# A change to a kernel

A Trainium2 kernel in Tile. Each change is traced through the code before it is run; then its result is given, and at the end why.

## The inputs

From the reference program:

~~~python
D_MODEL = 1024
BATCH = 1
SEQ = 512
DEPTH = 1
HEAD_DIM = 64
FOX_HEADS = 8
NSA_HEADS = 8
NSA_KV_HEADS = 2
CMP_BLOCK = 32
CMP_STRIDE = 16
CMP_HIDDEN = 256
SLC_BLOCK = 64
SLC_TOPK = 16
WINDOW = 512
Q_BLOCK = 128
N_GROUPS = 4
EXPERTS_PER_GROUP = 4
N_EXPERTS = N_GROUPS * EXPERTS_PER_GROUP
TOP_K_IN_GROUP = 2
D_EXPERT = 512
RMS_EPS = 1e-6
NEG_INF = -1e30
FORCE_SCORE = 1e4
FOX_W = FOX_HEADS * HEAD_DIM
NSA_W = NSA_HEADS * HEAD_DIM
NSA_KV_W = NSA_KV_HEADS * HEAD_DIM
IN_COLS = (FOX_W, FOX_W, FOX_W, FOX_HEADS,
           NSA_W, NSA_KV_W, NSA_KV_W, NSA_KV_W, NSA_KV_W, NSA_KV_W, NSA_KV_W, 3 * NSA_HEADS,
           D_MODEL, D_MODEL)
D_IN = sum(IN_COLS)
A_HEADS = 8
A_HEAD_DIM = 64
A_WIDTH = A_HEADS * A_HEAD_DIM
DECAY_LORA = 64
ICLR_LORA = 64
DECAY_SCALE = 0.6065306597
GN_EPS = 64e-5
B_HEADS = 8
QK_NOPE_DIM = 64
QK_ROPE_DIM = 32
V_HEAD_DIM = 64
Q_LORA_RANK = 256
KV_LORA_RANK = 128
B_WIDTH = B_HEADS * V_HEAD_DIM
ROPE_THETA = 10000.0
NORM_EPS = 1e-6
def setup_inputs(seed=0):
    out = dict(first_inputs(seed))
    for name, value in second_inputs(seed + 1).items():
        if name != "x":
            out[name + "_2"] = value
    return out
def setup_inputs(seed=0):
    import zlib
    import numpy as np
    out = dict(_drawn_inputs(seed))
    spreads = {}
    factors = {'fox_q_g': 6.794,
     'fox_k_g': 3.632,
     'nsa_q_g': 7.496,
     'nsa_k_g': 5.155,
     'b_router': 8.0,
     'b_gate_2': 23.002,
     'k_k_2': 47.704,
     'gn_bias_2': 57.281,
     'g_q_2': 8.0,
     'g_kv_2': 6.847,
     'w0_2': 3.307,
     'w_decay_up_2': 5.807,
     'w_iclr_up_2': 2.775,
     'k_a_2': 8.0,
     'gn_gain_2': 8.0}
    for name, (base, spread) in spreads.items():
        noise = np.random.default_rng([zlib.crc32(name.encode()), seed]).standard_normal(out[name].shape)
        drawn = base * np.exp(spread * noise) if base else spread * noise
        out[name] = __import__('jax').numpy.asarray(drawn.astype(out[name].dtype))
    for name, factor in factors.items():
        out[name] = (out[name] * factor).astype(out[name].dtype)
    return out
~~~

## The kernel

This version passes the check below. Parts that the changes do not touch are left out, as marked.

~~~python
import math
from contextlib import ExitStack
import numpy as np
import concourse.bass as bass
import concourse.tile as tile
from concourse import mybir
from concourse._compat import with_exitstack
FT = mybir.dt.float32
FR = mybir.dt.float32r
F16 = mybir.dt.float16
BF = mybir.dt.bfloat16
I32 = mybir.dt.int32
AF = mybir.ActivationFunctionType
OP = mybir.AluOpType
# ... lines 15 to 17 left out
S = 512
# ... lines 19 to 25 left out
LA, LH, CX, GE = (4,6,3,2)
# ... lines 27 to 32 left out
class Ctx:
    def __init__(self, tc, es):
        self.tc, self.nc, self.es = tc, tc.nc, es
        self.cst = es.enter_context(tc.tile_pool(name="cst", bufs=1))
        self.sm = None
        self.turn, self.share = 0, SHARE
        self.cv = {}
        self.ps = es.enter_context(tc.tile_pool(name="ps", bufs=1, space=PSUM))
        self.dram = es.enter_context(tc.tile_pool(name="dr", bufs=1, space=DRAM))
        self.wp = None
    def bank(self, tag, shape, dt=FT):
        bufs = {"mm": 2, "s": 2, "pt": 2, "pv": 1, "x": 1}[tag]
        return self.ps.tile(shape, dt, name=tag, tag=tag, bufs=bufs)
# ... lines 46 to 61 left out
        for _ in range(3):
# ... lines 63 to 69 left out
    def split(self, hi, lo, src, scale=1.0):
        nc = self.nc
        nc.scalar.activation(hi, src, AF.Copy, scale=scale)
# ... lines 73 to 100 left out
        for _, f in loads + products:
# ... lines 102 to 105 left out
        ws, bank = [], {}
# ... lines 107 to 126 left out
    def silu2_to_dram(self, pool, dst, scale=lambda i: 0.5):
# ... lines 128 to 144 left out
    def merge(self, pool, tag, x, w, gd, md, mix, mh, ml):
        nc = self.nc
        late = []
        for c0 in (0, 512):
# ... lines 149 to 153 left out
            def turn(i, k0, m):
                pt = self.bank("pt", [128, 4, 128])
                for k in range(4):
                    nc.tensor.transpose(pt[:, k], m[:, 128 * k:128 * k + 128], self.ident)
                ts = slice(128 * i, 128 * i + 128)
                self.split(mh[:, k0:k0 + 4, ts], ml[:, k0:k0 + 4, ts], pt, 0.5)
# ... lines 160 to 176 left out
        for _, f in loads[:first]:
# ... lines 178 to 197 left out
        for _, f in products[-8:]:
# ... lines 199 to 204 left out
        ps = self.bank("pt", [128, S])
# ... lines 206 to 209 left out
    def constants(self):
# ... lines 211 to 213 left out
        self.ident = cst.tile([128, 128], FT)
        nc.vector.tensor_scalar(self.ident, relf, 0.0, None, op0=OP.is_equal)
# ... lines 216 to 219 left out
    def vectors(self, spec, bank="pt"):
# ... lines 221 to 234 left out
        pt = self.bank(bank, [128, S])
        nc.tensor.transpose(pt[:, :total], rows, self.ident[:total, :total])
        cv = self.cst.tile([128, total], FT, name="cvec")
        nc.vector.tensor_copy(cv, pt[:, :total])
        self.cv |= {k: cv[:, a:b] for k, (a, b) in cols.items()}
class Fill:
# ... lines 241 to 257 left out
    def pull(self, time):
        self.debt += time
        while self.steps and self.debt > 0:
            _, t, f = self.steps.pop(0)
            self.debt -= t
            f()
# ... lines 264 to 267 left out
class Attention:
# ... lines 269 to 274 left out
    def pair(self, two, gcol, name, bufs):
        c, nc = self.c, self.c.nc
        pt = c.bank("x", [128, S])
        for i in range(NT):
            nc.tensor.transpose(pt[:, 128 * i:128 * i + 128], two[:, i].rearrange("p a b -> p (a b)"), c.ident)
        hi = self.pool.tile([128, S], FR, name=name + "h", bufs=bufs)
        lo = self.pool.tile([128, S], FR, name=name + "l", bufs=bufs)
        c.split(hi, lo, pt, gcol)
        return hi, lo
# ... lines 284 to 295 left out
    def values(self, z, nh, pool, name):
        c, nc = self.c, self.c.nc
        mx = c.sm.tile([128, 1], FT, name="vmx")
        nc.vector.tensor_reduce(mx, z, axis=AX.XY, op=OP.max, apply_absolute_value=True)
        ma = c.sm.tile([128, 1], FT, name="vma")
        nc.gpsimd.partition_all_reduce(ma, mx, 128, bass.bass_isa.ReduceOp.max)
        nc.vector.tensor_scalar(ma, ma, 1e-30, None, op0=OP.max)
        sc = c.sm.tile([128, 1], FT, name="vsc")
        nc.vector.reciprocal(sc, ma)
        nc.vector.tensor_scalar(sc, sc, PSC, None, op0=OP.mult)
        back = c.sm.tile([128, 1], FT, name=name + "b", bufs=1)
        nc.vector.tensor_scalar(back, ma, 1.0 / PSC, None, op0=OP.mult)
        vh = pool.tile([128, NT, nh, 65], F16, name=name + "h", bufs=1)
        vl = pool.tile([128, NT, nh, 65], F16, name=name + "l", bufs=1)
        nc.gpsimd.memset(vh[:, :, :, 64:], 1.0)
        nc.gpsimd.memset(vl[:, :, :, 64:], 0.0)
        z = z.rearrange("p i (h d) -> p i h d", d=64)
        nc.scalar.activation(vh[:, :, :, :64], z, AF.Copy, scale=sc)
        nc.vector.scalar_tensor_tensor(vl[:, :, :, :64], z, sc, vh[:, :, :, :64], op0=OP.mult, op1=OP.subtract)
        return vh, vl, back
    def run(self, jobs, fill, rate, hooks=()):
# ... lines 317 to 371 left out
        pt = c.bank("pt", [128, S])
# ... lines 373 to 379 left out
    def _values(self, live, u, n, tiles, jobs):
        c, nc, tc = self.c, self.c.nc, self.c.tc
        _, v, done = jobs[n]
# ... lines 383 to 407 left out
def _head_norm(c, z, w, name, scr_pool):
    nc = c.nc
    nh = w // 64
    ss = c.sm.tile([128, NT, nh], FT, name="hn" + name, bufs=1)
    for i in range(NT):
        sq = scr_pool.tile([128, 512], FT, name="t", bufs=2)
# ... lines 414 to 416 left out
def first_mixer(c, I, at, hh, hl):
    nc, tc = c.nc, c.tc
    w_in = I["w_in"][0]
    A = Attention(c, at)
# ... lines 421 to 446 left out
    pt = c.bank("x", [128, S])
# ... lines 448 to 454 left out
        for _, f in steps[a][1][8 * i + k0:8 * i + k0 + 4]:
            f()
    def turn(i, q):
        pt = c.bank("pt", [128, 4, 128])
        for k in range(4):
            nc.tensor.transpose(pt[:, k], x[i][:, 512 * q + 128 * k:512 * q + 128 * k + 128], c.ident)
        nc.vector.tensor_mul(xgs[i % 2][:, 512 * q:512 * q + 512].rearrange("p (k n) -> p k n", k=4), pt,
                             gain[:, 4 * q:4 * q + 4, None].to_broadcast([128, 4, 128]))
# ... lines 463 to 513 left out
    def values():
        fx["v"] = A.values(z["zv"], 8, at, "vf")
    def norm(name):
        fx[name] = _head_norm(c, z["z" + name], 512, name, at)
    def fox(h):
        def scale():
            if h % 2 == 0:
                hs = slice(64 * h, 64 * h + 128)
# ... lines 522 to 541 left out
    def turn(i):
        if i == 0:
            ot.extend(at.tile([128, 4, S], FR, name="oah", tag=t, bufs=1) for t in ("kv", "b2"))
        c.token_T(z["zq"], ot[0], [ot[1][:, k] for k in range(4)], i)
# ... lines 546 to 579 left out
    fill = Fill(jobs, c.part_bufs)
# ... lines 581 to 585 left out
    pt = c.bank("pt", [128, NT, 32])
# ... lines 587 to 589 left out
    nc.scalar.activation(gt, gt, AF.Exp, scale=-1.0)
# ... lines 591 to 597 left out
    nc.scalar.activation(sp, sp, AF.Exp, scale=-1.0)
# ... lines 599 to 624 left out
def _compress(c, I, A, at, which, kv, cols, fill):
# ... lines 626 to 636 left out
    pt = c.bank("x", [128, S])
    for i in range(NT):
        nc.tensor.transpose(pt[:, 128 * i:128 * i + 128], kv[:, i, cols:cols + 128], c.ident)
    for g in range(2):
        gs = slice(64 * g, 64 * g + 64)
# ... lines 642 to 650 left out
    ps = c.bank("x", [128, 512])
# ... lines 652 to 663 left out
    nc.scalar.activation(hid, hid, AF.Tanh, scale=math.sqrt(2.0 / math.pi))
# ... lines 665 to 667 left out
    pt = c.bank("x", [128, 2, 64])
# ... lines 669 to 671 left out
class Nsa:
# ... lines 673 to 696 left out
    def keys(self, I, A, kv, fill):
        c, nc, at = self.c, self.c.nc, self.at
        pt = _compress(c, I, A, at, "k", kv, 0, fill)
# ... lines 700 to 704 left out
        ps = c.bank("x", [128, 512])
# ... lines 706 to 708 left out
        ss = c.sm.tile([64, 1], FT, name="kcs")
# ... lines 710 to 715 left out
        for g in range(2):
            gs = slice(64 * g, 64 * g + 64)
            c.split(self.kch[gs, 96:128], self.kcl[gs, 96:128], pk[gs, 32 * g:32 * g + 32], c.cv["nsa_k"][gs])
    def values(self, I, A, kv, fill):
        c, nc, at = self.c, self.c.nc, self.at
        hid = c.sm.tile([128, 2, 64], FT, name="hidh")
        nc.vector.tensor_copy(hid, _compress(c, I, A, at, "v", kv, 128, fill))
        w = A.weights(I["cmp_v_w2"][0], 64)
        for g in range(2):
            rh = at.tile([128, 2, 4, 32], FR, name="rh", tag="ph", bufs=2)
            rl = at.tile([128, 2, 4, 32], FR, name="rl", tag="pl", bufs=2)
            c.split(rh, rl, hid[:, :, None, 32 * g:32 * g + 32].to_broadcast([128, 2, 4, 32]))
            fill.pull((3.0, 1.0)[g])
            ps = c.bank("x", [128, 512])
            for k in range(2):
                c.mm3(ps[:, :64], rh[:, k].rearrange("p a b -> p (a b)"), rl[:, k].rearrange("p a b -> p (a b)"),
                      *w[k], k == 0, k == 1)
            for j in range(4):
                js = slice(32 * j, 32 * j + 32)
                c.split(self.vch[js, g, j], self.vcl[js, g, j], ps[js, :64])
    slopes = [2.0 ** -(h + 1.0) for h in range(8)]
    def start(self, A, proj, gt):
# ... lines 738 to 743 left out
        def norm(name, z, c0, w):
            self.r[name] = _head_norm(c, proj[z][:, :, c0:c0 + w], w, name, at)
        def values(b, z, c0):
            v = A.values(proj[z][:, :, c0:c0 + 128], 2, at, "vsw"[b::2])
            g = self.gt[:, :, :, b + 1]
            nc.vector.tensor_scalar(g, g, v[2], None, op0=OP.mult)
            self.v[b] = v[:2]
        return [gates, lambda: norm("n", "nq", 0, 512), lambda: norm("s", "kv", 256, 128), lambda: values(0, "kv", 384),
                lambda: norm("w", "kw", 0, 128), lambda: values(1, "kw", 128)]
    def jobs(self, A, out):
        c, nc, at = self.c, self.c.nc, self.at
        al, self.K, self.Q, two = {}, {}, {}, {}
        def keys(b):
            z = (self.z["kv"][:, :, 256:384], self.z["kw"][:, :, :128])[b]
            return A.scaled(z.rearrange("p i (a d) -> p i a d", a=2), self.r["sw"[b]])
# ... lines 759 to 761 left out
        def job(h, b):
            g, r = h // 4, h % 4
            def scale():
# ... lines 765 to 768 left out
            def turn():
                if r == 0:
                    self.Q[2 * g + b] = A.pair(two["q"], c.cv["nsa_q"], "q", 4)
# ... lines 772 to 789 left out
    def compressed(self, g):
        c, nc, at = self.c, self.c.nc, self.at
        gs = slice(64 * g, 64 * g + 64)
# ... lines 793 to 821 left out
        def turn():
            p = v["st"][:, 1]
            v["p"] = at.tile([128, 2, S], FR, name="pc", tag="vfh", bufs=1)
            pt = c.bank("x", [128, S])
            for i in range(NT):
                nc.tensor.transpose(pt[:, 128 * i:128 * i + 128], p[:, 128 * i:128 * i + 128], c.ident)
            c.split(v["p"][:, 0], v["p"][:, 1], pt)
        def values(i):
            ph, pl = v["p"][:, 0], v["p"][:, 1]
            ts = slice(128 * i, 128 * i + 128)
            pv = c.bank("x", [128, 4, 64])
            c.mm3(pv.rearrange("p a b -> p (a b)"), ph[:, ts], pl[:, ts], self.vch[:, g].rearrange("p a b -> p (a b)"),
                  self.vcl[:, g].rearrange("p a b -> p (a b)"), True, True)
            tmp = at.tile([128, 4, 64], FT, name="tmp", bufs=2)
            nc.vector.tensor_mul(tmp, pv, v["rs"][:, i, :, None].to_broadcast([128, 4, 64]))
            o = self.ob[:, i, 256 * g:256 * g + 256].rearrange("p (a b) -> p a b", b=64)
            nc.gpsimd.tensor_add(o, o, tmp)
# ... lines 839 to 843 left out
        def emit(i, ps, q=q):
# ... lines 845 to 850 left out
        for _, f in loads:
            f()
        for n, (_, f) in enumerate(products):
# ... lines 854 to 858 left out
def route(c, I, mh, ml, x2d, td, xp, keep):
# ... lines 860 to 894 left out
    def norm(a, b):
        nc.vector.tensor_add(ms[:, 0, a:b], ms[:, 0, a:b], ms[:, 1, a:b])
        rs = c.rsqrt(ms[:, 0, a:b], [128, b - a], 1.0 / D, 1e-6, f"rf{a}")
        for i in range(a, b):
            r[i] = rs[:, i - a:i - a + 1]
            t = xp.tile([128, D], FT, name="t", bufs=2)
            if i < 2:
                nc.vector.scalar_tensor_tensor(t, x1[i], r[i], grow, op0=OP.mult, op1=OP.mult)
            else:
                nc.scalar.activation(t[:, :512], x1[i][:, :512], AF.Copy, scale=r[i])
                nc.gpsimd.tensor_mul(t[:, :512], t[:, :512], grow[:, :512])
                nc.scalar.activation(t[:, 512:], xgs[1], AF.Copy, scale=r[i])
            nc.gpsimd.dma_start(td[128 * i:128 * i + 128], t)
    def after(i, q):
# ... lines 909 to 912 left out
        def turn():
            pt = c.bank("pt", [128, 4, 128])
            for k in range(4):
                nc.tensor.transpose(pt[:, k], xg[:, 128 * k:128 * k + 128], c.ident)
            c.split(th, tl, pt)
            nc.scalar.activation(c.bank("x", [128, 512]), x, AF.Square, accum_out=ms[:, q, i:i + 1])
            if q and i:
                norm(i if i > 1 else 0, i + 1)
# ... lines 921 to 958 left out
    pr = c.bank("pv", [128, NT + 1, 16])
# ... lines 960 to 984 left out
    R = keep.tile([128, NT, 16], FT, name="R")
# ... lines 986 to 1001 left out
    def slot_map(ranks, auxs, b):
        P = []
        for i in range(NT):
            p = sm.tile([128, NS], BF, name="P", bufs=8)
# ... lines 1006 to 1027 left out
def experts(c, I, td, x2d, pools, R, aux, cnt, slot_map):
# ... lines 1029 to 1069 left out
        pt = c.bank("pv", [128, 4, NS])
# ... lines 1071 to 1143 left out
    with tc.manual_schedule(engines=EM):
        ahead(2)
        x, hid, h, rest, late = {0: channels(xe[0])}, {}, {}, None, []
        for j, (e, n, k) in enumerate(pieces):
# ... lines 1148 to 1159 left out
            if (n, k) == (0, 1) and e + GE < 16:
                P, rest = slot(e + GE)
# ... lines 1162 to 1182 left out
    def combine(i):
        for q in range(2):
            ps = c.bank("s", [128, 512])
            qs = slice(512 * q, 512 * q + 512)
# ... lines 1187 to 1201 left out
def first_block(c, I, x2d):
# ... lines 1203 to 1205 left out
    c.hp = left.enter_context(tc.tile_pool(name="hp", bufs=1, reuse_waits="tile"))
# ... lines 1207 to 1209 left out
    with tc.manual_schedule(engines={mybir.EngineType.PE}):
# ... lines 1211 to 1217 left out
        with tc.tile_pool(name="xr", bufs=1, side="right", reuse_waits="tile") as xp:
            routed = route(c, I, mh, ml, x2d, td, xp, rw)
    left.close()
    with tc.tile_pool(name="mo", bufs=1, reuse_waits="tile") as mo:
        early = experts(c, I, td, x2d, (mo, rw), *routed)
    return early, right
KAPPA = 0.6065306597
CH = 64
NC = S // CH
# ... lines 1227 to 1229 left out
class Rwkv:
    def __init__(self, c, I, rk, pr, rr):
        self.c, self.I, self.rk, self.pr, self.rr = c, I, rk, pr, rr
# ... lines 1233 to 1238 left out
        self.incl = cst.tile([128, CH], FT, name="incl")
        nc.vector.tensor_scalar(self.incl, rel, 0.0, None, op0=OP.is_ge)
        self.strict = cst.tile([128, CH], FT, name="strict")
        nc.vector.tensor_scalar(self.strict, rel, 0.0, None, op0=OP.is_gt)
        self.ones2 = cst.tile([128, 128], FT, name="ones2")
        nc.vector.memset(self.ones2, 0.0)
        for h in range(2):
            hs = slice(64 * h, 64 * h + 64)
# ... lines 1247 to 1250 left out
    def prepare(self, uh, ul, fill, rate):
        c, nc, I, rk, pr = self.c, self.c.nc, self.I, self.rk, self.pr
# ... lines 1253 to 1258 left out
        nc.vector.tensor_scalar(self.ka2, c.cv["k_a"], 0.5, None, op0=OP.mult)
        f = self.shifted(uh, ul, 12, "f_v")
        fill.pull(rate)
        th = pr.tile([64, S], FT, name="f_r", bufs=1)
        nc.scalar.activation(th, f[:64], AF.Tanh)
        tw = pr.tile([128, S], FR, name="tw", tag="Pm", bufs=1)
        ta = pr.tile([128, S], FR, name="ta", tag="iP", bufs=1)
        nc.scalar.activation(tw[:64], th, AF.Copy)
        nc.vector.tensor_sub(tw[64:], th, tw[:64].bitcast(FT))
        nc.scalar.activation(ta[64:], f[64:], AF.Copy)
        nc.vector.tensor_sub(ta[:64], f[64:], ta[64:].bitcast(FT))
        ups = []
        for name, th_, tl_ in (("w_decay_up_2", "C", "P"), ("w_iclr_up_2", "kr", "f_k")):
# ... lines 1272 to 1274 left out
            wh = pr.tile([128, S], FR, name=name[:4] + "h", tag=th_, bufs=1)
            wl = pr.tile([128, S], FR, name=name[:4] + "l", tag=tl_, bufs=1)
# ... lines 1277 to 1279 left out
        nc.vector.tensor_scalar(half[:, :4], c.cv["w0"], 0.5, None, op0=OP.mult)
        nc.vector.tensor_scalar(half[:, 4:], c.cv["a0"], 0.5, None, op0=OP.mult)
        self.sig = []
        sw = rk.tile([128, 4, S], FT, name="sw")
        for p in range(4):
            ws = slice(128 * p, 128 * p + 128)
            out = []
            for (wh, wl), t, b, nm in ((ups[0], tw, "w0", "sw"), (ups[1], ta, "a0", "av")):
# ... lines 1288 to 1290 left out
                o = sw[:, p] if nm == "sw" else rk.tile([128, S], FT, name=nm, bufs=4)
                nc.scalar.activation(o, ps, AF.Tanh, bias=half[:, 4 * (b == "a0") + p:4 * (b == "a0") + p + 1], scale=0.5)
# ... lines 1293 to 1295 left out
            self.sig.append(out)
    def shifted(self, uh, ul, j, name):
        c, nc = self.c, self.c.nc
        piece = c.weight_piece(self.I["w_in_2"][:, 128 * j:128 * j + 128].rearrange("(k p) n -> p k n", p=128), [8, 128])
        ps = c.bank("mm", [128, 512])
        linear_T(c, uh, ul, piece, 128, ps)
        nc.vector.tensor_mul(ps, ps, self.rr)
        f = self.pr.tile([128, S], FT, name=name, bufs=1)
        nc.scalar.activation(f, ps, AF.Copy, scale=self.mu1[:, j:j + 1])
        nc.vector.scalar_tensor_tensor(f[:, 1:], ps[:, :S - 1], c.cv["mu"][:, j:j + 1], f[:, 1:], op0=OP.mult, op1=OP.add)
        return f
    def alloc(self):
        rk = self.rk
        self.GR = [rk.tile([128, NC, 2, CH], FT, name="GR", bufs=4) for _ in range(4)]
        self.BKd = self.c.dram.tile([4, 128, NC, 128], FT, name="BKd")
        self.Gmd = self.c.dram.tile([4, 128, NC, 128], FT, name="Gmd")
# ... lines 1312 to 1411 stand in the diff
            return rk.tile([128, 32, 32], FT, name=name, bufs=3, tag="s4")
        A = s4("A")
        nc.vector.transpose(A.rearrange("p a b -> p (a b)"), self.Ac.rearrange("p t a b -> p (t a b)"))
        Ti = s4("Ti")
        nc.gpsimd.iota(Ti, pattern=[[1, 32], [-1, 32]], base=0, channel_multiplier=0, allow_small_or_imprecise_dtypes=True)
        nc.vector.tensor_scalar(Ti, Ti, 0.0, None, op0=OP.is_equal)
        for j in range(31):
            n, m = 31 - j, j + 1
            tmp = rk.tile([128, 272], FT, name="itmp", tag="sq", bufs=1)
            t = tmp[:, :n * m].rearrange("p (a b) -> p a b", b=m)
            nc.vector.tensor_mul(t, A[:, j + 1:, j:j + 1].to_broadcast([128, n, m]),
                                 Ti[:, j:j + 1, :m].to_broadcast([128, n, m]))
            nc.vector.tensor_add(Ti[:, j + 1:, :m], Ti[:, j + 1:, :m], t)
            fill.pull(rate)
        Tt = s4("Tt")
# ... lines 1427 to 1466 stand in the diff
        yT = rk.tile([128, 4, S], FT, name="yT", tag="sw", bufs=1)
        yt = c.hp.tile([128, 2, 4, S], FR, name="yt", tag="f16", bufs=2)
        var = {}
        st = None
        def centre(cc):
            y = yT[:, :, CH * cc:CH * cc + CH]
            ps = c.bank("x", [128, 4, CH])
            nc.tensor.matmul(ps, self.ones2, y, start=True, stop=True)
            nc.vector.scalar_tensor_tensor(y, ps, -1.0 / 64, y, op0=OP.mult, op1=OP.add)
            sq = rk.tile([128, 4, CH], FT, name="ysq", tag="sq", bufs=1)
            nc.scalar.activation(sq, y, AF.Square)
            return sq
        def spread(cc, sq):
            ps = c.bank("x", [128, 4, CH])
            nc.tensor.matmul(ps, self.ones2, sq, start=True, stop=True)
            if cc % 4 == 0:
                var[0] = rk.tile([128, 4, S // 2], FT, name="var", tag="s4", bufs=3)
            nc.vector.tensor_scalar(var[0][:, :, CH * (cc % 4):CH * (cc % 4) + CH], ps, 1.0 / 64, 64e-5,
                                    op0=OP.mult, op1=OP.add)
            if cc % 4 == 3:
                self.finish(cc // 4, yT, var[0], zad, yt)
        for cc in range(NC):
            BK = rk.tile([128, 4, 128], FT, name="BKc", tag="BK", bufs=2)
            Gm = rk.tile([128, 4, 2, CH], FT, name="Gmc", tag="Gm", bufs=2)
            nc.sync.dma_start(BK, self.BKd[:, :, cc].rearrange("a p n -> p a n"))
            nc.sync.dma_start(Gm.rearrange("p a h t -> p a (h t)"), self.Gmd[:, :, cc].rearrange("a p n -> p a n"))
            U5 = self.UV[:64, cc].rearrange("p (a h) v -> p a h v", h=2)
            R = rk.tile([128, 4, CH], FT, name="R", bufs=1)
            if cc:
                pr = c.bank("s", [128, 4, CH])
                for p in range(4):
                    for h in range(2):
                        hs = slice(64 * h, 64 * h + 64)
                        nc.tensor.matmul(pr[hs, p], self.GR[p][hs, cc, 0], st[hs, p], start=True, stop=True)
                for h in range(2):
                    hs = slice(64 * h, 64 * h + 64)
                    nc.vector.tensor_add(R[hs], pr[hs], U5[:, :, h])
            else:
                for h in range(2):
                    nc.vector.tensor_copy(R[64 * h:64 * h + 64], U5[:, :, h])
            fill.pull(rate / 3)
            if cc:
                sq = centre(cc - 1)
            pu = c.bank("s", [128, 4, CH])
# ... lines 1511 to 1517 stand in the diff
            if cc + 1 < NC:
                pn = c.bank("pv", [128, 4, CH])
                for p in range(4):
                    for h in range(2):
                        hs = slice(64 * h, 64 * h + 64)
                        nc.tensor.matmul(pn[hs, p], BK[:, p, hs], self.UV[:, cc, 2 * p + h], start=True, stop=True)
                sn = rk.tile([128, 4, CH], FT, name="st", bufs=2)
                if cc:
                    nc.gpsimd.tensor_mul(sn, st, self.PC[:, :, cc:cc + 1].to_broadcast([128, 4, CH]))
                    nc.vector.tensor_add(sn, sn, pn)
                else:
                    nc.vector.tensor_copy(sn, pn)
            fill.pull(rate / 3)
            if cc:
                spread(cc - 1, sq)
            py = c.bank("pt", [128, 4, CH])
            last = None
            for p in range(4):
                for h in range(2):
                    hs = slice(64 * h, 64 * h + 64)
                    uv, gm = self.UV[:, cc, 2 * p + h], Gm[:, p, h]
                    def group():
                        if cc:
                            nc.tensor.matmul(py[hs, p], st[hs, p], self.GR[p][hs, cc, 1], start=True, stop=False)
                        return nc.tensor.matmul(py[hs, p], uv, gm, start=not cc, stop=True)
# ... lines 1543 to 1547 left out
            nc.scalar.activation(yT[:, :, CH * cc:CH * cc + CH], py, AF.Copy)
            if cc + 1 < NC:
                st = sn
        fill.pull(rate / 3)
        sq = centre(NC - 1)
        fill.pull(rate / 3)
        spread(NC - 1, sq)
        return yt
    def finish(self, a, yT, v, zad, yt):
        c, nc, rk = self.c, self.c.nc, self.rk
        ts = slice(256 * a, 256 * a + 256)
        y = yT[:, :, ts]
        z = rk.tile([128, 4, S // 2], FT, name="z", tag="s4", bufs=3)
        nc.sync.dma_start(z, zad[:, :, ts].rearrange("a p n -> p a n"))
        nc.scalar.activation(v, v, AF.Ln)
        nc.scalar.activation(v, v, AF.Exp, scale=-0.5)
        nc.vector.tensor_mul(y, y, v)
        for p in range(4):
            pc = slice(p, p + 1)
            nc.vector.tensor_scalar(y[:, p], y[:, p], c.cv["gn_gain"][:, pc], c.cv["gn_bias"][:, pc],
                                    op0=OP.mult, op1=OP.add)
            nc.gpsimd.tensor_add(y[:, p], y[:, p], self.bv[p][:, ts])
        nc.vector.scalar_tensor_tensor(y, y, 0.5, z, op0=OP.mult, op1=OP.mult)
        c.split(yt[:, 0, :, ts], yt[:, 1, :, ts], y)
def trig(c, I, pool):
# ... lines 1573 to 1605 left out
    def turn():
        pt = c.bank("mm", [128, S])
        for i in range(NT):
            nc.tensor.transpose(pt[:, 128 * i:128 * i + 128], cs[:, i], c.ident)
        qs = -1.0 / math.sqrt(96.0)
        csq = pool.tile([128, S], FT, name="sg", bufs=2)
        nc.gpsimd.memset(csq[:64], qs)
        nc.scalar.activation(csq[64:], pt[64:], AF.Copy, scale=qs)
        c.csqd = c.dram.tile([128, S], FT, name="csqd")
        nc.sync.dma_start(c.csqd, csq)
    return turn
def mla(c, I, ml, zc, zbd, od, fill, rate):
    nc = c.nc
    A = Attention(c, ml)
# ... lines 1620 to 1624 left out
    ss = c.sm.tile([128, 2, NT], FT, name="lss")
    sq = c.bank("s", [128, 512])
# ... lines 1627 to 1633 left out
    kr = ml.tile([128, NT, 128], FT, name="kr", tag="t2", bufs=1)
# ... lines 1635 to 1643 left out
    pt = c.bank("pt", [128, S])
# ... lines 1645 to 1654 left out
        pt = c.bank("pt", [128, S])
# ... lines 1656 to 1678 left out
        ps = c.bank("pt", [128, 512])
# ... lines 1680 to 1686 left out
    def keys(h):
        pk = c.bank("x", [128, 512])
        w2 = [x[:, 0, h:h + 2].rearrange("p h n -> p (h n)") for x in (wkh, wkl)]
        c.mm3(pk, w2[0], w2[1], ckv[:, 0], ckv[:, 1], True, True)
        for a in range(2):
            kh, kl = K[(h + a) % 4]
            c.split(kh[:64], kl[:64], pk[64 * a:64 * a + 64])
# ... lines 1694 to 1723 left out
def second_block(c, I, x2d, early, right, out):
# ... lines 1725 to 1728 left out
    c.hp = left.enter_context(tc.tile_pool(name="hp2", bufs=1, reuse_waits="tile"))
    c.small(left, "sm3")
    c2 = left.enter_context(tc.tile_pool(name="c2", bufs=1, reuse_waits="tile"))
    uh = c.hp.tile([128, 8, S], FR, name="uh", tag="f16", bufs=2)
    ul = c.hp.tile([128, 8, S], FR, name="ul", tag="f16", bufs=2)
    zc = c2.tile([128, NT, 416], FT, name="zc")
    with tc.tile_pool(name="xp2", bufs=1, reuse_waits="tile") as xp, tc.manual_schedule(engines={mybir.EngineType.PE}):
        x, get, grow, scr, ws = early
        c.turned(x, get, lambda: grow, [xp.tile([128, D], FT, name="xg", bufs=2) for _ in range(2)], scr, uh, ul,
                 c.linear_steps(uh, ul, w_in, 2176, 416, lambda i, ps: nc.scalar.activation(zc[:, i], ps, AF.Copy), ws),
                 2)
        for i in range(NT):
            nc.scalar.activation(zc[:, i], zc[:, i], AF.Copy, scale=c.r[:, i:i + 1])
# ... lines 1742 to 1749 left out
    def z_a(p):
        ws, bank = [], {}
# ... lines 1752 to 1754 left out
        def product(k):
            if k == 0:
                bank[0] = c.bank("mm", [128, 512])
            c.mm3(bank[0], *ws[k], uh[:, k], ul[:, k], k == 0, k == 7)
            if k == 7:
                z = zs[:, p]
                nc.scalar.activation(z, bank[0], AF.Copy)
# ... lines 1762 to 1764 left out
    def z_b(c0):
        return c.linear_steps(uh, ul, w_in, 2592 + c0, 256, c.silu2_to_dram(c2, lambda i:
# ... lines 1767 to 1771 left out
    def gate(c0):
        def emit(i, ps):
            sg = c2.tile([128, 512], FT, name="sg", bufs=2)
            nc.vector.scalar_tensor_tensor(sg[:, :256], ps, c.r[:, i:i + 1], brs[c0], op0=OP.mult, op1=OP.add)
            nc.scalar.activation(sg[:, :256], sg[:, :256], AF.Tanh, scale=0.5)
            nc.sync.dma_start(gd[128 * i:128 * i + 128, c0:c0 + 256], sg[:, :256])
        loads, products = c.linear_steps(uh, ul, w_in, 3104 + c0, 256, emit)
        return loads + [(0, lambda: bias(c0))], products
    with tc.tile_pool(name="ml", bufs=1, reuse_waits="tile") as ml, tc.manual_schedule(engines={mybir.EngineType.PE}):
        fill = Fill({f"z{c0}": z_b(c0) for c0 in (0, 256)} | {f"g{c0}": gate(c0) for c0 in range(0, D, 256)}, c.part_bufs)
        mla(c, I, ml, zc, zbd, od, fill, lambda u: 1.06)
    with tc.tile_pool(name="rk", bufs=1, reuse_waits="tile") as rk, ExitStack() as es:
        with tc.tile_pool(name="pr", bufs=1, side="right", reuse_waits="tile") as pr:
# ... lines 1785 to 1792 stand in the diff
        def load(a):
            od2[a] = c2.tile([128, 2, 512], FT, name="od2", tag="zc", bufs=1)
            nc.sync.dma_start(od2[a], od[256 * a:256 * a + 256].rearrange("(i p) n -> p i n", p=128))
        def turn(i):
            if i == 0:
                ot.extend(pr.tile([128, 4, S], FR, name=n) for n in ("oh", "ol"))
            pt = c.bank(("pv", "x")[i % 2], [128, 4, 128])
            for k in range(4):
                nc.tensor.transpose(pt[:, k], od2[i // 2][:, i % 2, 128 * k:128 * k + 128], c.ident)
            js = slice(128 * i, 128 * i + 128)
            c.split(ot[0][:, :, js], ot[1][:, :, js], pt)
        def up(c0):
            m = []
            def gated(i, ps):
# ... lines 1807 to 1810 left out
                nc.scalar.activation(v, v, AF.Tanh, scale=0.5)
# ... lines 1812 to 1815 left out
            loads, products = c.linear_steps(uh, ul, w_in, 4128 + c0, 256, gated)
# ... lines 1817 to 1819 left out
        zs = rk.tile([128, 4, S], FT, name="zs", tag="sw", bufs=1)
        with tc.manual_schedule(engines={mybir.EngineType.PE}):
            load(0)
            jobs = {"z0": z_a(0), "z1": z_a(1), "t0": ([], [(1.0, lambda: turn(0)), (1.0, lambda: turn(1)), (0.0, lambda: load(1))]),
                    "z2": z_a(2), "z3": z_a(3), "t1": ([], [(1.0, lambda: turn(2)), (1.0, lambda: turn(3))])}
# ... lines 1825 to 1827 left out
            W.invert(fill, 1.2)
            fill.until("z3")
            yt = W.chain(fill, 3.4, zad)
            fill.until(None)
    c.share = SHARE
    with tc.tile_pool(name="fin", bufs=1, reuse_waits="tile") as fin:
        mix = [fin.tile([128, 2, D], FT, name="mix", bufs=2) for _ in range(2)]
# ... lines 1835 to 1837 left out
        nc.sync.dma_start(grow, I["g_post_2"][None, :].to_broadcast([128, D]))
        fm = [fin.tile([128, D], FT, name="fm", bufs=4) for _ in range(NT)]
        ss = fin.tile([128, NT, 2], FT, name="fss")
        def emit(i, ps, c0):
            nc.vector.tensor_mul(fm[i][:, c0:c0 + 512], ps, grow[:, c0:c0 + 512])
            scr = fin.tile([128, 512], FT, name="fscr", bufs=2)
            nc.scalar.activation(scr, ps, AF.Square, accum_out=ss[:, i, c0 // 512:c0 // 512 + 1])
# ... lines 1845 to 1883 left out
~~~

## The check

Each version is built for the chip and then run in the instruction-level simulator with its race detector on. The run must end, and the outputs must be finite and agree with the reference within bounds. A version can fail by a data race, a semaphore race, a deadlock, NaN or inf, wrong values, a read of memory that it has not written, or a refusal by the build. The simulator fills memory that was never written with NaN and refuses most reads of bytes that still belong to an earlier tile. Tile gives a tile its slot at its first write; tiles of one tag take their slots in the order in which the code first writes them, while other ready work may be reordered; a deadlock over slots is found when the kernel is built. The race detector takes semaphore waits and drains, with what follows from them, as order. Queue order serves between TensorE's matmuls and transposes, except in the row-tile case below; on another engine it does not order a compute instruction's write after an earlier compute instruction's read, whatever the distance. It also counts as data races, when nothing orders them, two engines on one PSUM bank and 32-partition quadrant, reads included; two matmuls from different row tiles of one tiling mode into one bank and quadrant; and two Pool instructions in which different Q7 cores both read or both write the same 16 partitions, the cores being counted from each operand's start partition. A wait on an engine's compute instruction covers its earlier compute instructions. Most reads of SBUF or PSUM bytes last written under another tensor's name are refused, padding included.

## Change 1, to the kernel above

~~~diff
--- before.py
+++ after.py
@@ -1312,100 +1312,141 @@
         self.UV = rk.tile([128, NC, 8, CH], FT, name="UV")
         self.bv = []
         self.PC = rk.tile([128, 4, NC], FT, name="PC")
-        self.Ac = rk.tile([128, 32, 4, 8], FT, name="s4a", bufs=3, tag="s4")
-        self.A21 = rk.tile([128, 4, 8, 32], FT, name="A21")
-    def pair(self, uh, ul, p, fill, rate):
-        c, nc, rk = self.c, self.c.nc, self.rk
-        sw, av = self.sig[p]
-        pc = slice(p, p + 1)
-        def T(name):
-            return self.pr.tile([128, S], FT, name=name, bufs=1)
-        C = T("C")
+        self.Ac = rk.tile([128, 32, NC, 4], FT, name="s4a", bufs=3, tag="s4")
+        self.A21 = rk.tile([128, NC, 4, 32], FT, name="A21")
+    def pairs(self, uh, ul, fill, rates):
+        self.decay(0)
+        self.keys(uh, ul, 0)
+        fill.pull(rates[0])
+        self.norm(0)
+        self.receptances(uh, ul, 0)
+        self.values(uh, ul, 0)
+        for p in range(4):
+            more = p < 3
+            if more:
+                self.keys(uh, ul, p + 1)
+            else:
+                fill.pull(rates[1])
+            self.bonus(p)
+            self.turn(p)
+            if more:
+                self.decay(p + 1)
+                self.norm(p + 1)
+            else:
+                fill.pull(rates[1])
+            self.blocks(p, 0)
+            if more:
+                self.receptances(uh, ul, p + 1)
+            else:
+                fill.pull(rates[1])
+            self.blocks(p, 1)
+            if more:
+                self.values(uh, ul, p + 1)
+            else:
+                fill.pull(rates[1])
+            self.own(p)
+    v8 = "p (a b) -> p a b"
+    def T(self, name):
+        return self.pr.tile([128, S], FT, name=name, bufs=1)
+    def decay(self, p):
+        c, nc = self.c, self.c.nc
+        sw = self.sig[p][0]
+        C = self.T("C")
         nc.vector.tensor_tensor_scan(C, self.reset.rearrange("p a b -> p (a b)"), sw, 0.0, op0=OP.mult, op1=OP.add)
         nc.gpsimd.tensor_sub(sw, C, sw)
-        P, Pm, iP = T("P"), T("Pm"), T("iP")
-        nc.scalar.activation(P, C, AF.Exp, scale=-KAPPA)
-        nc.scalar.activation(iP, C, AF.Exp, scale=KAPPA)
-        nc.scalar.activation(Pm, sw, AF.Exp, scale=-KAPPA)
-        P8 = P.rearrange("p (a b) -> p a b", b=CH)
-        nc.vector.tensor_copy(self.PC[:, p], P8[:, :, CH - 1])
-        fk = self.shifted(uh, ul, 4 + p, "f_k")
-        kr = T("kr")
-        nc.vector.tensor_scalar(kr, fk, c.cv["k_k"][:, pc], None, op0=OP.mult)
-        sq = rk.tile([128, S], FT, name="sq", bufs=1)
-        nc.scalar.activation(sq, kr, AF.Square)
-        fill.pull(rate[0])
+        self.P, self.Pm, self.iP = self.T("P"), self.T("Pm"), self.T("iP")
+        nc.scalar.activation(self.P, C, AF.Exp, scale=-KAPPA)
+        nc.scalar.activation(self.iP, C, AF.Exp, scale=KAPPA)
+        nc.scalar.activation(self.Pm, sw, AF.Exp, scale=-KAPPA)
+        nc.vector.tensor_copy(self.PC[:, p], self.P.rearrange(self.v8, b=CH)[:, :, CH - 1])
+    def keys(self, uh, ul, p):
+        c, nc, rk = self.c, self.c.nc, self.rk
+        self.fk = self.shifted(uh, ul, 4 + p, "f_k")
+        self.kr = self.T("kr")
+        nc.vector.tensor_scalar(self.kr, self.fk, c.cv["k_k"][:, p:p + 1], None, op0=OP.mult)
+        self.sq = rk.tile([128, S], FT, name="sq", bufs=1)
+        nc.scalar.activation(self.sq, self.kr, AF.Square)
+    def norm(self, p):
+        c, nc, rk = self.c, self.c.nc, self.rk
+        pc, v8, kr, sq, av = slice(p, p + 1), self.v8, self.kr, self.sq, self.sig[p][1]
         ps = c.bank("s", [128, S])
         nc.tensor.matmul(ps, self.ones2, sq, start=True, stop=True)
         nc.vector.tensor_scalar(sq, ps, 1e-24, None, op0=OP.max)
         nc.scalar.activation(sq, sq, AF.Ln, scale=float(2 ** 20))
         nc.scalar.activation(sq, sq, AF.Exp, scale=-0.5)
         nc.vector.scalar_tensor_tensor(kr, kr, 1024.0, sq, op0=OP.mult, op1=OP.mult)
-        GR = self.GR[p]
-        v8 = "p (a b) -> p a b"
-        nc.vector.scalar_tensor_tensor(GR[:, :, 0], kr.rearrange(v8, b=CH), -1.0, Pm.rearrange(v8, b=CH),
+        nc.vector.scalar_tensor_tensor(self.GR[p][:, :, 0], kr.rearrange(v8, b=CH), -1.0, self.Pm.rearrange(v8, b=CH),
                                        op0=OP.mult, op1=OP.mult)
-        GL = rk.tile([128, NC, 2, CH], FT, name="GL", tag="g4", bufs=2)
+        iP8 = self.iP.rearrange(v8, b=CH)
+        GL = self.GL = rk.tile([128, NC, 2, CH], FT, name="GL", tag="g4", bufs=2)
         nc.vector.scalar_tensor_tensor(kr, av, 1.0, kr, op0=OP.add, op1=OP.mult)
-        nc.vector.scalar_tensor_tensor(GL[:, :, 0], kr.rearrange(v8, b=CH), 0.5, iP.rearrange(v8, b=CH),
-                                       op0=OP.mult, op1=OP.mult)
+        nc.vector.scalar_tensor_tensor(GL[:, :, 0], kr.rearrange(v8, b=CH), 0.5, iP8, op0=OP.mult, op1=OP.mult)
         nc.vector.tensor_scalar(av, av, self.ka2[:, pc], self.ka1[:, pc], op0=OP.mult, op1=OP.add)
-        nc.vector.tensor_mul(av, fk, av)
-        nc.vector.tensor_mul(GL[:, :, 1], av.rearrange(v8, b=CH), iP.rearrange(v8, b=CH))
-        H = rk.tile([128, NC, 2, CH], FT, name="H", tag="g4", bufs=2)
-        nc.gpsimd.tensor_mul(H, GL, self.PC[:, p, :, None, None].to_broadcast([128, NC, 2, CH]))
-        fr = self.shifted(uh, ul, p, "f_r")
-        nc.vector.tensor_mul(GR[:, :, 1], fr.rearrange(v8, b=CH), P8)
-        nc.vector.scalar_tensor_tensor(fr, fr, c.cv["r_k"][:, pc], av, op0=OP.mult, op1=OP.mult)
-        fv = self.shifted(uh, ul, 8 + p, "f_v")
-        fill.pull(rate[1])
+        nc.vector.tensor_mul(av, self.fk, av)
+        nc.vector.tensor_mul(GL[:, :, 1], av.rearrange(v8, b=CH), iP8)
+        self.H = rk.tile([128, NC, 2, CH], FT, name="H", tag="g4", bufs=2)
+        nc.gpsimd.tensor_mul(self.H, GL, self.PC[:, p, :, None, None].to_broadcast([128, NC, 2, CH]))
+    def receptances(self, uh, ul, p):
+        c, nc = self.c, self.c.nc
+        self.fr = self.shifted(uh, ul, p, "f_r")
+        nc.vector.tensor_mul(self.GR[p][:, :, 1], self.fr.rearrange(self.v8, b=CH), self.P.rearrange(self.v8, b=CH))
+        nc.vector.scalar_tensor_tensor(self.fr, self.fr, c.cv["r_k"][:, p:p + 1], self.sig[p][1], op0=OP.mult, op1=OP.mult)
+    def values(self, uh, ul, p):
+        self.fv = self.shifted(uh, ul, 8 + p, "f_v")
+    def bonus(self, p):
+        c, nc, rk = self.c, self.c.nc, self.rk
         ps = c.bank("s", [128, S])
-        nc.tensor.matmul(ps, self.ones2, fr, start=True, stop=True)
+        nc.tensor.matmul(ps, self.ones2, self.fr, start=True, stop=True)
         bv = rk.tile([128, S], FT, name="bv", tag="av", bufs=4)
-        nc.vector.tensor_mul(bv, ps, fv)
+        nc.vector.tensor_mul(bv, ps, self.fv)
         self.bv.append(bv)
+    def turn(self, p):
+        c, nc, rk = self.c, self.c.nc, self.rk
         BK = rk.tile([128, NC, 128], FT, name="BK", bufs=2)
         for q in range(2):
-            qs = slice(4 * q, 4 * q + 4)
             pt = c.bank("pt", [128, 4, 128])
             for j in range(4):
                 t0 = CH * (4 * q + j)
-                nc.tensor.transpose(pt[:64, j], fv[:, t0:t0 + CH], c.ident)
-            nc.scalar.activation(self.UV[64:, qs, 2 * p:2 * p + 2].rearrange("p c h v -> p c (h v)"), pt[:64], AF.Copy)
+                nc.tensor.transpose(pt[:64, j], self.fv[:, t0:t0 + CH], c.ident)
+            nc.scalar.activation(self.UV[64:, 4 * q:4 * q + 4, 2 * p:2 * p + 2].rearrange("p c h v -> p c (h v)"),
+                                 pt[:64], AF.Copy)
+        for q in range(2):
             pt = c.bank("pt", [128, 4, 128])
             for j in range(4):
-                nc.tensor.transpose(pt[:, j], H[:, 4 * q + j].rearrange("p a b -> p (a b)"), c.ident)
-            nc.scalar.activation(BK[:, qs], pt, AF.Copy)
+                nc.tensor.transpose(pt[:, j], self.H[:, 4 * q + j].rearrange("p a b -> p (a b)"), c.ident)
+            nc.scalar.activation(BK[:, 4 * q:4 * q + 4], pt, AF.Copy)
         nc.sync.dma_start(self.BKd[p], BK)
-        Bt = rk.tile([128, NC, 2, CH], FT, name="Bt", tag="s4", bufs=3)
-        Gm = rk.tile([128, NC, 2, CH], FT, name="Gm", bufs=2)
-        for q in range(2):
-            qs, a2 = slice(4 * q, 4 * q + 4), slice(2 * q, 2 * q + 2)
-            gs = [c.bank("s", [128, 2, 2, 128]) for _ in range(2)]
-            for i in range(4):
-                cc = 4 * q + i
-                for h in range(2):
-                    hs = slice(64 * h, 64 * h + 64)
-                    nc.tensor.matmul(gs[h][:, i // 2, i % 2], GL[hs, cc].rearrange("p a b -> p (a b)"),
-                                     GR[hs, cc].rearrange("p a b -> p (a b)"), start=True, stop=True)
-            for h, g in enumerate(gs):
-                for j in range(2):
-                    for b in range(2):
-                        o = 64 * j + 32 * b
-                        ss = slice(32 * b, 32 * b + 32)
-                        nc.vector.tensor_mul(self.Ac[o:o + 32, :, a2, 2 * p + h].rearrange("p t a -> p a t"),
-                                             g[ss, :, j, 32 * b:32 * b + 32],
-                                             self.strict[ss, None, 32 * b:32 * b + 32].to_broadcast([32, 2, 32]))
-                    nc.scalar.activation(self.A21[64 * j:64 * j + 32, a2, 2 * p + h], g[:32, :, j, 32:64], AF.Copy)
-                g4 = g.rearrange("p a j t -> p (a j) t")
-                nc.vector.tensor_mul(Gm[:, qs, h], g4[:, :, CH:], self.incl[:, None, :].to_broadcast([128, 4, CH]))
-                nc.vector.tensor_mul(Bt[64:, qs, h], g4[64:, :, :CH], self.strict[64:, None, :].to_broadcast([64, 4, CH]))
-        nc.sync.dma_start(self.Gmd[p], Gm.rearrange("p c h t -> p c (h t)"))
+    def blocks(self, p, q):
+        c, nc, rk = self.c, self.c.nc, self.rk
+        if q == 0:
+            self.Bt = rk.tile([128, NC, 2, CH], FT, name="Bt", tag="s4", bufs=3)
+            self.Gm = rk.tile([128, NC, 2, CH], FT, name="Gm", bufs=2)
+        Bt, Gm, GL, GR = self.Bt, self.Gm, self.GL, self.GR[p]
+        qs = slice(4 * q, 4 * q + 4)
+        gs = [c.bank("s", [128, 4, 128]) for _ in range(2)]
+        for i in range(4):
+            for h in range(2):
+                hs = slice(64 * h, 64 * h + 64)
+                nc.tensor.matmul(gs[h][:, i], GL[hs, 4 * q + i].rearrange("p a b -> p (a b)"),
+                                 GR[hs, 4 * q + i].rearrange("p a b -> p (a b)"), start=True, stop=True)
+        for h, g in enumerate(gs):
+            nc.vector.tensor_mul(Bt[64:, qs, h], g[64:, :, :CH], self.strict[64:, None, :].to_broadcast([64, 4, CH]))
+            for b in range(2):
+                o, ss = 64 * h + 32 * b, slice(32 * b, 32 * b + 32)
+                nc.scalar.activation(self.Ac[o:o + 32, :, qs, p].rearrange("p t a -> p a t"), g[ss, :, ss], AF.Copy)
+            nc.scalar.activation(self.A21[64 * h:64 * h + 32, qs, p], g[:32, :, 32:64], AF.Copy)
+            nc.vector.tensor_mul(Gm[:, qs, h], g[:, :, CH:], self.incl[:, None, :].to_broadcast([128, 4, CH]))
+        if q:
+            nc.sync.dma_start(self.Gmd[p], Gm.rearrange("p c h t -> p c (h t)"))
+    def own(self, p):
+        c, nc = self.c, self.c.nc
+        pb = c.bank("s", [128, NC, CH])
+        for cc in range(NC):
+            for h in range(2):
+                nc.tensor.matmul(pb[64 * h:64 * h + 64, cc], self.Bt[64:, cc, h], self.UV[64:, cc, 2 * p + h],
+                                 start=True, stop=True)
         for h in range(2):
-            pb = c.bank("s", [64, NC, CH])
-            for cc in range(NC):
-                nc.tensor.matmul(pb[:, cc], Bt[64:, cc, h], self.UV[64:, cc, 2 * p + h], start=True, stop=True)
-            nc.scalar.activation(self.UV[:64, :, 2 * p + h], pb, AF.Copy)
+            nc.scalar.activation(self.UV[:64, :, 2 * p + h], pb[64 * h:64 * h + 64], AF.Copy)
     def invert(self, fill, rate):
         c, nc, rk = self.c, self.c.nc, self.rk
         def s4(name):
@@ -1427,40 +1468,35 @@
         nc.vector.transpose(Tt.rearrange("p a b -> p (a b)"), Ti.rearrange("p a b -> p (a b)"))
         Tr = s4("Tr")
         nc.vector.transpose(Tr.rearrange("p a b -> p (a b)"), Ti.rearrange("p t s -> p s t"))
-        TT = [rk.tile([128, 2, 2, 4, CH], FT, name="TT", tag="g4", bufs=2) for _ in range(2)]
+        TT = [rk.tile([128, 4, 4, CH], FT, name="TT", tag="g4", bufs=2) for _ in range(2)]
         for a in range(2):
             nc.gpsimd.memset(TT[a], 0.0)
-        Tt5 = Tt.rearrange("p t (a h) -> p a h t", a=4)
-        Tr5 = Tr.rearrange("p s (a h) -> p a h s", a=4)
-        Zs = s4("Zs").rearrange("p (a h) s -> p a h s", a=4)
-        for j in range(2):
-            q0, q1 = slice(64 * j, 64 * j + 32), slice(64 * j + 32, 64 * j + 64)
-            for a in range(0, 4, 2):
-                pz = c.bank("s", [128, 2, 8, 32])
-                for aa in range(2):
-                    for h in range(8):
-                        nc.tensor.matmul(pz[q1, aa, h], self.A21[q0, a + aa, h], Tr5[q0, a + aa, h], start=True, stop=True,
-                                         tile_position=(64 * j, 64 * j + 32))
-                nc.scalar.activation(Zs[q1, a:a + 2], pz[q1], AF.Copy)
+        Tt5 = Tt.rearrange("p t (a r) -> p a r t", a=NC)
+        Tr5 = Tr.rearrange("p s (a r) -> p a r s", a=NC)
+        Zs = s4("Zs").rearrange("p (a r) s -> p a r s", a=NC)
+        for h in range(2):
+            q0, q1 = slice(64 * h, 64 * h + 32), slice(64 * h + 32, 64 * h + 64)
+            for a in range(0, NC, 4):
+                pz = c.bank("s", [128, 4, 4, 32])
+                for aa in range(4):
+                    for p in range(4):
+                        nc.tensor.matmul(pz[q1, aa, p], self.A21[q0, a + aa, p], Tr5[q0, a + aa, p], start=True, stop=True,
+                                         tile_position=(64 * h, 64 * h + 32))
+                nc.scalar.activation(Zs[q1, a:a + 4], pz[q1], AF.Copy)
             fill.pull(rate)
+            for b, qb in ((0, q0), (1, q1)):
+                for a in range(2):
+                    nc.vector.tensor_copy(TT[a][qb, :, :, 32 * b:32 * b + 32], Tt5[qb, 4 * a:4 * a + 4])
+        fill.pull(2 * rate)
+        for a in range(0, NC, 4):
+            pz = c.bank("pt", [128, 4, 4, 32])
             for h in range(2):
-                for b, qb in ((0, q0), (1, q1)):
-                    o = 64 * h + 32 * b
-                    for a in range(2):
-                        nc.vector.tensor_copy(TT[a][o:o + 32, :, j, :, 32 * b:32 * b + 32], Tt5[qb, 2 * a:2 * a + 2, h::2])
-        fill.pull(2 * rate)
-        for a in range(0, 4, 2):
-            for j in range(2):
-                q1 = slice(64 * j + 32, 64 * j + 64)
-                pz = c.bank("pt", [128, 2, 4, 32])
-                for aa in range(2):
-                    for h in range(8):
-                        o = 64 * (h % 2)
-                        nc.tensor.matmul(pz[o:o + 32, aa, h // 2], Zs[q1, a + aa, h], Tt5[q1, a + aa, h], start=True, stop=True,
-                                         tile_position=(64 * j + 32, o))
-                for h in range(2):
-                    o = slice(64 * h, 64 * h + 32)
-                    nc.scalar.activation(TT[a // 2][o, :, j, :, 32:], pz[o], AF.Copy)
+                q0, q1 = slice(64 * h, 64 * h + 32), slice(64 * h + 32, 64 * h + 64)
+                for aa in range(4):
+                    for p in range(4):
+                        nc.tensor.matmul(pz[q0, aa, p], Zs[q1, a + aa, p], Tt5[q1, a + aa, p], start=True, stop=True,
+                                         tile_position=(64 * h + 32, 64 * h))
+                nc.scalar.activation(TT[a // 4][q0, :, :, 32:], pz[q0], AF.Copy)
         self.TT = TT
     def chain(self, fill, rate, zad):
         c, nc, rk = self.c, self.c.nc, self.rk
@@ -1511,7 +1547,7 @@
             for p in range(4):
                 for h in range(2):
                     hs = slice(64 * h, 64 * h + 64)
-                    nc.tensor.matmul(pu[hs, p], self.TT[cc // 4][hs, cc // 2 % 2, cc % 2, p], R[hs, p], start=True, stop=True)
+                    nc.tensor.matmul(pu[hs, p], self.TT[cc // 4][hs, cc % 4, p], R[hs, p], start=True, stop=True)
             nc.vector.tensor_copy(U5[:, :, 0], pu[:64])
             nc.scalar.activation(U5[:, :, 1], pu[64:], AF.Copy)
             fill.pull(rate / 3)
@@ -1785,8 +1821,7 @@
             W = Rwkv(c, I, rk, pr, rr)
             W.prepare(uh, ul, fill, 12.5)
             W.alloc()
-            for p in range(4):
-                W.pair(uh, ul, p, fill, (2.0, 1.4))
+            W.pairs(uh, ul, fill, (2.0, 2.9))
             fill.until(None)
         pr = es.enter_context(tc.tile_pool(name="ob", bufs=1, side="right", reuse_waits="tile"))
         ot, od2 = [], {}
~~~

### Trace

1. The diff, hunk by hunk.
- `Ac` becomes `[128, 32, NC, 4]` and `A21` becomes `[128, NC, 4, 32]`. Sizes are unchanged: 4096 B per partition each.
- `pair` splits into `decay`, `keys`, `norm`, `receptances`, `values`, `bonus`, `turn`, `blocks` and `own`. `pairs` drives them, interleaving pair p+1 with pair p. Tiles now travel through `self.P/Pm/iP/fk/kr/sq/GL/H/fr/fv/Bt/Gm`. Tags: g4 (2 slots), s4 (3), av (4), sq (1).
- `blocks` copies raw Gram blocks into `Ac` on ScalarE with no strict mask. Partitions are now 64h+32b.
- `own` uses one `[128, NC, CH]` bank for both heads.
- `invert` has new `TT`, `Tt5`, `Tr5` and `Zs` views and new tile positions.
- `chain` indexes `TT[cc // 4][hs, cc % 4, p]`.
- The call site becomes `W.pairs(uh, ul, fill, (2.0, 2.9))`.

2. Is the dropped strict mask needed for `Ac`? The copy gives `Ac[s, t, a, p]`. The 32x32 transpose gives `A[m, t, s]` with m = 4a+p. `invert` reads only `A[:, j + 1:, j:j + 1]`, which is t > s: for j=0 it is rows 1..31, for j=15 rows 16..31, and for j=30 row 31. Those are exactly the entries that the mask kept. The mask was redundant.

3. Shapes in `blocks`. `g` is `[128, 4, 128]`, 2048 B, one bank. `g[ss, :, ss]` is [32, 4, 32], and the target `self.Ac[o:o + 32, :, qs, p]` rearranged is also [32, 4, 32]. `A21` takes [32, 4, 32] on both sides. ScalarE reads PSUM and writes SBUF, with starts at 0 or 32 in and 64h+32b out, all quadrant starts. The shapes match.

4. `invert`, first product. `pz` `[128, 4, 4, 32]` is 2048 B. For h=0 the rows are 0..31 and the output is 32..63, at position (0, 32). For h=1 they are 64..95 and 96..127, at (64, 96). Each bank has a single row tile. `Tt5` splits m into (a r) with a=8, which agrees with m = 4a+p.

5. `invert`, second product: can two row tiles meet in a bank and quadrant? For h=0 the position is (32, 0), writing quadrant 0. For h=1 it is (96, 64), writing quadrant 2. They share a bank but not a quadrant. The Trainium skill's PSUM page ties the collision to bank × quadrant, and ScalarE reads only `pz[q0]` of the finished head. No pair meets.

6. `TT` coverage. `TT[a][qb, :, :, 32b:32b+32]` takes `Tt5[qb, 4a:4a+4]`, [32, 4, 4, 32] on both sides. The memset covers the zero quarter, and the second product fills columns 32.. of `q0`. In `chain`, cc=0 reads TT[0] index 0, cc=5 reads TT[1] index 1, and cc=7 reads TT[1] index 3. These are the chunks 4a+i that were stored.

7. `own`. Both heads contract partitions 64..127, one row group, into output halves 0 and 64. The bank is [128, 8, 64] fp32 = 2048 B. `UV[64:]` comes from `turn(p)` and `Bt` from `blocks(p, ...)`, both earlier. The two evacuations write `UV[:64]` for h=0 and h=1. Nothing is missing.

8. Carried names, by hand. Before the loop: decay(0), keys(0), norm(0), receptances(0), values(0). Trip p=0: keys(1), bonus(0), turn(0), decay(1), norm(1), blocks(0,0), receptances(1), blocks(0,1), values(1), own(0).
- `fk`, `kr`, `sq`: keys(1) replaces them after norm(0) has used them.
- `P`, `Pm`, `iP`: decay(1) replaces them after norm(0) and receptances(0).
- `fr`, `fv`: bonus(0) and turn(0) read them before receptances(1) and values(1).
- `H`: turn(0) reads H of pair 0 before norm(1) sets the next.
- `GL`: norm(1) executes `GL = self.GL = rk.tile(...)`, and afterwards blocks(0,0) executes `Bt, Gm, GL, GR = self.Bt, self.Gm, self.GL, self.GR[p]`. Which pair does it get?

9. The answer is pair 1. blocks(0,·) multiplies GL of pair 1 by `GR[0]`. Trip 1 multiplies GL(2) by GR[1], and trip 2 multiplies GL(3) by GR[2]. Trip 3 has `more` false, so it uses GL(3) with GR[3] and is right. Before the change, GL and GR of one pair were multiplied. Pairs 0, 1 and 2 therefore get foreign `Ac`, `A21`, `Bt` and `Gm`, on every schedule.

10. Does this also deadlock on the g4 slots? First writes run GL0, H0, GL1, H1. GL0 has no reader after norm(0), since `blocks` never asks for it, so its slot frees. H0 frees after turn(0). GL2 waits for blocks(0,1) reading GL1, which is earlier in PE order. There is no cycle and no stale read. For av, bv(p) takes the slot of av(p), last read in receptances(p), which is earlier.

11. How large are the wrong numbers? A matched entry carries iP(s)·Pm(t), i.e. exp(KAPPA·(C_s − C_{t-1})), at most 1 for s < t. Mismatched, channels of two pairs meet: exp(KAPPA·(C'_s − C_{t-1})). A sigmoid rate difference d makes this about exp(0.61·d·s), with s up to 62 inside a chunk. For d=0.5 and s=48 that is near e^14.5, reduced by normalised keys (about 1/64 per channel product, e^-4.2).

12. The inverse is a 31-step substitution, `Ti[:, j + 1:, :m]` plus products. The path through all sources multiplies 31 such entries. Average e^10 gives e^310, against an fp32 limit near e^88. Even d≈0.2 gives roughly e^(5.9−4.2) per step, finite there, but `chain` then multiplies over eight chunks and squares in `centre`, which overflows above about 1e19. Overflow gives inf, inf−inf gives NaN, and in `finish` `Exp(-0.5·Ln(inf))` = 0 times inf also gives NaN.

13. The draws of `w0` and the decay factors are left out. Only `w0_2` ×3.307 and `w_decay_up_2` ×5.807 are visible, and both widen the rate spread between channels. With uniformly tiny rates the results would stay finite and merely wrong.

14. Weighing. The one fault, `self.GL` replaced by norm(p+1) before blocks(p), is certain. It is neither a race nor a slot problem. The forecast is failure. The unbounded exponent ratio fed to a triangular inverse makes overflow to inf or NaN somewhat likelier than finite wrong values, which remain the close alternative.

Verdict before the run: it produces NaN or inf (chance of passing: 2 in 100).

### Result

The version produced NaN or inf.

~~~text
NonfiniteError: itmp_15021 has 42 nonfinite elements, 0.1708984375%
~~~

## Trying a fix

Steps 8 and 9 found it: `blocks` reads the next pair's `self.GL`. In `itmp_15021`, 42 elements at 0.1708984375% make 24576, or 128 x 192: `j` 7 or 23 in `invert`. `turn(p)` can hold the right tile; `H` moves there so no g4 write waits forward.

~~~diff
--- before.py
+++ after.py
@@ -1385,6 +1385,4 @@
         nc.vector.tensor_mul(av, self.fk, av)
         nc.vector.tensor_mul(GL[:, :, 1], av.rearrange(v8, b=CH), iP8)
-        self.H = rk.tile([128, NC, 2, CH], FT, name="H", tag="g4", bufs=2)
-        nc.gpsimd.tensor_mul(self.H, GL, self.PC[:, p, :, None, None].to_broadcast([128, NC, 2, CH]))
     def receptances(self, uh, ul, p):
         c, nc = self.c, self.c.nc
@@ -1403,4 +1401,7 @@
     def turn(self, p):
         c, nc, rk = self.c, self.c.nc, self.rk
+        GL = self.GLp = self.GL
+        self.H = rk.tile([128, NC, 2, CH], FT, name="H", tag="g4", bufs=2)
+        nc.gpsimd.tensor_mul(self.H, GL, self.PC[:, p, :, None, None].to_broadcast([128, NC, 2, CH]))
         BK = rk.tile([128, NC, 128], FT, name="BK", bufs=2)
         for q in range(2):
@@ -1422,5 +1423,5 @@
             self.Bt = rk.tile([128, NC, 2, CH], FT, name="Bt", tag="s4", bufs=3)
             self.Gm = rk.tile([128, NC, 2, CH], FT, name="Gm", bufs=2)
-        Bt, Gm, GL, GR = self.Bt, self.Gm, self.GL, self.GR[p]
+        Bt, Gm, GL, GR = self.Bt, self.Gm, self.GLp, self.GR[p]
         qs = slice(4 * q, 4 * q + 4)
         gs = [c.bank("s", [128, 4, 128]) for _ in range(2)]
~~~

`turn(p)` runs before `norm(p + 1)`, so `self.GLp` gives both `blocks` calls the tile of their own pair. The g4 order stays GL0, H0, GL1, H1: GL1 follows the transposes of H0, and H1 follows `blocks(0, 1)`, the last reader of GL0. Two slots suffice and no space is added. The remaining risk is a fault in the new `invert` layout or in left-out lines that the nonfinite values hid. Chance of passing: 86 in 100.

The patched version passed the check.

The run confirms that each pair's `GL` now reaches both `blocks` calls and that two g4 slots suffice; the patched version was not run on a chip. The patch cures the fault. It gives up making `H` ahead inside `norm(p + 1)`. That move was not tested alone, so its need is not proven; indexing `GL` by pair in `norm` and `blocks` is another place to mend.

## Why change 1 failed

The deciding rule comes from the code: a Python attribute yields its latest binding. Before the change, `GL` and `GR` were locals of `pair`, so one call both filled and used them. Tile orders the reads of the wrong tile correctly, so a chip would compute the same wrong products. Only the growth path is a matter of likelihood, since the decay values are not printed.

The trace in hindsight. The forecast was right, and steps 8 and 9 decided it. Steps 11 to 13 estimated growth from a guessed rate difference with the decay draws unprinted; the message reports nonfinite values, and places them in the `itmp` product of `invert`, before `chain` or `finish`, which step 12 also listed as candidates. Step 10's g4 account holds for the failing version only: in the patched version `GL` of pair p stays live through `blocks(p, 1)`, `H` is made in `turn(p)`, and the same two g4 slots passed. The patched version also keeps the unmasked `Ac` copy and the tile positions of steps 2, 4 and 5.

To carry over. When a loop body is split into methods and software-pipelined through object attributes, list for each attribute the calls that rebind it against the last call that reads the old value, and index by iteration, or hold under a second name, any that overlap.
